# A change to a kernel

A Trainium2 kernel in raw Bass. Each change is traced through the code before it is run; then its result is given, and at the end why.

## The inputs

From the reference program:

~~~python
D_MODEL = 1024
BATCH = 1
SEQ = 512
DEPTH = 1
HG_HEADS = 8
HG_HEAD_DIM = 128
HG_WIDTH = HG_HEADS * HG_HEAD_DIM
HG_CHUNK = 64
LRU_WIDTH = D_MODEL
LRU_HEADS = 8
LRU_HEAD_DIM = LRU_WIDTH // LRU_HEADS
LRU_CONV = 4
LRU_C = 8.0
CONV_WIDTH = D_MODEL
CONV_KERNEL = 31
N_BRANCH = 3
D_FF = 2816
MIX_COLS = (4 * HG_WIDTH) + (2 * LRU_WIDTH) + (2 * CONV_WIDTH) + (N_BRANCH * D_MODEL)
_first_inputs = first_inputs
_narrow_inputs = first_inputs
GRID_W = 64
CTX_LEN = 256
A_HEADS = 8
A_HEAD_DIM = 64
D_A = A_HEADS * A_HEAD_DIM
LORA_W = 64
LORA_A = 64
LORA_G = 128
B_HEADS = 8
B_HEAD_DIM = 64
D_B = B_HEADS * B_HEAD_DIM
WIN_H = 8
WIN_W = 16
N_EXPERTS = 16
N_GROUPS = 4
EXPERTS_PER_GROUP = N_EXPERTS // N_GROUPS
TOP_K = 2
D_EXPERT = 512
RMS_EPS = 1e-6
GN_EPS = 64e-5
IN_SPLITS = (D_A, D_A, D_A, 2 * LORA_W, 2 * LORA_A, LORA_G, D_B, D_B, D_B, D_MODEL, D_MODEL)
IN_COLS = sum(IN_SPLITS)
IN_OFFSETS = tuple(int(o) for o in np.cumsum(IN_SPLITS)[:-1])
def setup_inputs(seed=0):
    out = dict(first_inputs(seed))
    for name, value in second_inputs(seed + 1).items():
        if name != "x":
            out[name + "_2"] = value
    return out
def setup_inputs(seed=0):
    import zlib
    import numpy as np
    out = dict(_drawn_inputs(seed))
    spreads = {}
    factors = {'cv_dw_b': 3.132,
     'cv_ln_g': 4.837,
     'cv_ln_b': 4.827,
     'ctx_2': 8.0,
     'c_ctx_2': 8.0,
     'mod_b_2': 8.0,
     'norm1_g_2': 8.0,
     'norm2_g_2': 37.686,
     'rw_w0_2': 43.512,
     'rw_w_lora_b_2': 64.0,
     'rw_a0_2': 64.0,
     'rw_a_lora_b_2': 64.0,
     'rw_k_k_2': 64.0,
     'rw_k_a_2': 64.0,
     'rw_r_k_2': 3.138,
     'rw_ln_g_2': 64.0,
     'rw_ln_b_2': 64.0,
     'na_q_g_2': 8.0,
     'na_k_g_2': 8.0,
     'na_rpb_2': 8.0,
     'proj_b_2': 7.306,
     'router_bias_2': 8.0}
    for name, (base, spread) in spreads.items():
        noise = np.random.default_rng([zlib.crc32(name.encode()), seed]).standard_normal(out[name].shape)
        drawn = base * np.exp(spread * noise) if base else spread * noise
        out[name] = jnp.asarray(drawn.astype(out[name].dtype))
    for name, factor in factors.items():
        out[name] = (out[name] * factor).astype(out[name].dtype)
    return out
~~~

## The kernel

This version passes the check below. Parts that the changes do not touch are left out, as marked.

~~~python
from contextlib import ExitStack
import numpy as np
import concourse.bass as bass
from concourse import mybir
ALU = mybir.AluOpType
ACT = mybir.ActivationFunctionType
AX = mybir.AxisListType
F32 = mybir.dt.float32
U32 = mybir.dt.uint32
F32R = mybir.dt.float32r
P = 128
T = 512
TC = 256
TA = T + TC
D = 1024
DT = D // P
FF = 2816
FT = FF // P
HEADS = 8
SLAB = 8
RING = 4
# ... lines 22 to 39 left out
NPAR = _at
# ... lines 41 to 44 left out
SLAB_AT = {}
_at = 0
for _n, _c in PARTS:
    SLAB_AT[_n] = _at
    _at += _c
N_SLABS = _at
SPLIT_AT = {}
# ... lines 52 to 54 left out
        SPLIT_AT[_n] = _at
        _at += _c
class Steps:
    def __init__(self, sem, names, base=0):
        self.sem, self.names, self.base = sem, names.split(), base
        assert len(set(self.names)) == len(self.names)
    def at(self, unit, name):
        return unit * len(self.names) + (self.base + self.names.index(name) + 1)
# ... lines 63 to 66 left out
        self.sem = sem
        self.value = {mark: n + 1 for n, mark in enumerate(marks)}
        assert len(self.value) == len(marks)
    def at(self, name, unit):
        return self.value[name, unit]
    def end(self):
        return len(self.value)
def hybrid_block_kernel(nc, stream, par, x_t, mod_w, c_rows, vbias, gate_w, masks, ctx_t, rpb, router_w, lora, experts, spill, gates_dram, xs_dram, ys_dram, out):
    ctx = ExitStack()
    with ctx:
        def sb(name, shape, dt=F32):
            return ctx.enter_context(nc.sbuf_tensor(name, shape, dt))
        def sem(name):
            return ctx.enter_context(nc.semaphore(name))
# ... lines 81 to 86 left out
        ring, ring_r = both_types("ring", [P, RING, SLAB, P])
        resid, resid_r = both_types("resid", [P, DT, T])
        xn, xn_r = both_types("xn", [P, DT, T])
        pv = sb("pv", [P, NPAR])
        negpv = sb("negpv", [P, 1])
        ones = sb("ones", [P, P])
# ... lines 93 to 107 left out
        hid_hi = part_of_mem("hid_hi", 0, [FT, T])
        hid_lo = part_of_mem("hid_lo", FT * T, [FT, T])
        ffn_xh = part_of_mem("ffn_xh", 2 * FT * T, [DT, T])
        whi = part_of_mem("whi", 61 * T, [RING, SLAB, P])
# ... lines 112 to 114 left out
        WHI = {"hv0": whi_h, "hq0": whi_h, "hv1": whi_h, "hgrn": whi_h, "lru": whi_h, "in2": whi2, "v2": whi2, "gates": whi2, "proj": whi3, "out2": whi3}
        y_hg, y_lru, merged = (big[:, i, :, :] for i in range(3))
        y_cv = mem[:, 45 * T:53 * T].rearrange("p (a t) -> p a t", t=T)
        xh1 = part_of_mem("xh1", 24 * T, [DT, T])
        gu = part_of_mem("gu", 52 * T, [2, T], F32)
        psum = ctx.enter_context(nc.psum_tensor("psum", [P, 8, T], F32))
        def col(name, i=0, n=1):
            a = PAR_AT[name]
            return pv[:, a + i:a + i + n] if isinstance(i, int) else pv[:, bass.ds(i + a, n)]
# ... lines 124 to 129 stand in the diff
        setup_v = Steps(sem("setup_dve"), "m t0 smx s1 lb omlb al u c sp0 sp1 sp2 sp3 sp4")
# ... lines 131 to 136 left out
        w_hi = sem("w_hi")
        w_lo = sem("w_lo")
        x_hi = sem("x_hi")
        x_lo = sem("x_lo")
        INPUT_AT = {name: DT * n for n, name in enumerate(("ffn1", "mix", "merged", "ffn2", "in2", "ctx", "merged2"))}
# ... lines 142 to 145 left out
        hid_ready = sem("hid_ready")
        ffo_ready = sem("ffo_ready")
        def slab(part, j, i=0, per=0):
            g = SLAB_AT[part] + j
            assert per % RING == 0
            return g % RING, (g // RING + 1 + i * (per // RING)) * 16
        def use_slab(pe, part, j, i=0, per=0):
            s, v = slab(part, j, i, per)
            pe.wait_ge(slab_in[s], v)
# ... lines 155 to 176 stand in the diff
                act.activation(xh[:, j, :], xn[:, j, :], ACT.Copy).then_inc(x_hi, 1)
        def x_lo_tile(dve, name, xh, j):
            dve.wait_ge(x_hi, INPUT_AT[name] + j + 1)
            dve.tensor_tensor(xn_r[:, j, :], xn[:, j, :], f(xh[:, j, :]), ALU.subtract).then_inc(x_lo, 1)
        def start_pool(pool):
            pool.memset(ones[:, :], 1.0).then_inc(const_ready, 1)
            pool.memset(ident[:, :], 0.0).then_inc(const_ready, 1)
            pool.memset(same_block[:, :, :], 0.0).then_inc(const_ready, 1)
            pool.memset(chunk_start, 1.0).then_inc(const_ready, 1)
            pool.memset(eps[:, 0:1], 1e-6).then_inc(const_ready, 1)
            pool.memset(eps[:, 1:2], 1e-5).then_inc(const_ready, 1)
            pool.memset(eps[:, 2:3], 0.0).then_inc(const_ready, 1)
            pool.memset(eps[:, 3:4], 64e-6).then_inc(const_ready, 1)
# ... lines 190 to 197 stand in the diff
            n += 2
            for li, L in enumerate(LEVELS):
                right = same_block[:, li, :].rearrange("p (b h c) -> p b h c", h=2, c=L)[:, :, 1, :]
                pool.memset(right, 1.0).then_inc(const_ready, 1)
                pool.wait_ge(const_ready, n + 1)
                pool.affine_select(out=right, in_=right, compare_op=ALU.is_ge, fill=0.0, base=0,
                                   pattern=[[-2 * L, P // (2 * L)], [0, L]], channel_multiplier=1).then_inc(const_ready, 1)
                pool.wait_ge(const_ready, n + 2)
                pool.affine_select(out=right, in_=right, compare_op=ALU.is_ge, fill=0.0, base=L - 1,
                                   pattern=[[2 * L, P // (2 * L)], [0, L]], channel_multiplier=-1).then_inc(const_ready, 1)
                n += 3
# ... lines 209 to 219 stand in the diff
                    sp.wait_ge(slab_used, i * RING + (r + 1 - RING))
                    sp.dma_start(ring[:, r, :, :], stream[i * RING + r]).then_inc(slab_in[r], 16)
            for g in range(last, N_SLABS):
                sp.wait_ge(slab_used, g + 1 - RING)
                sp.dma_start(ring[:, g % RING, :, :], stream[g]).then_inc(slab_in[g % RING], 16)
        def start_act(act):
            a, v = setup, setup_v
            act.wait_ge(v.sem, v.at(0, "t0"))
            act.activation(lb[:, 0, :], lb[:, 0, :], ACT.Exp).then_inc(a.sem, 1)
            act.wait_ge(v.sem, v.at(0, "al"))
            act.activation(lru_c[:, :], lru_c[:, :], ACT.Exp, scale=-1.0).then_inc(a.sem, 1)
            act.wait_ge(v.sem, v.at(0, "u"))
            act.activation(scr[:, 8:16], scr[:, 0:8], ACT.Ln).then_inc(a.sem, 1)
        def start_dve(dve):
            a, v = setup, setup_v
            dve.wait_ge(par_in, 16)
            lg = col("lb_logits", 0, DT)
            def step(ins, name):
                dve.wait_ge(v.sem, v.at(0, name))
            step(dve.tensor_copy(lb[:, 1, :], lg).then_inc(v.sem, 1), "m")
            dve.tensor_tensor(lb[:, 0, :], lg, lb[:, 1, :], ALU.subtract).then_inc(v.sem, 1)
            dve.wait_ge(a.sem, a.at(0, "e"))
            step(dve.reciprocal(lb[:, 1, :], lb[:, 0, :]).then_inc(v.sem, 1), "smx")
            step(dve.tensor_tensor(lb[:, 1, :], lb[:, 0, :], lb[:, 1, :], ALU.mult).then_inc(v.sem, 1), "s1")
            step(dve.tensor_tensor(lb[:, 0, :], lb[:, 1, :], lb[:, 1, :], ALU.subtract).then_inc(v.sem, 1), "lb")
            dve.tensor_scalar(lb[:, 1, :], lb[:, 0, :], -1.0, 1.0, ALU.mult, ALU.add).then_inc(v.sem, 1)
            lam = col("lambda", 0, DT)
            dve.scalar_tensor_tensor(lru_c[:, :], lam, -1.0, lam, ALU.mult, ALU.max).then_inc(v.sem, 1)
            dve.wait_ge(a.sem, a.at(0, "lnu"))
            step(dve.tensor_scalar(scr[:, 0:8], lru_c[:, :], 1.0, None, ALU.add).then_inc(v.sem, 1), "u")
            step(dve.scalar_tensor_tensor(scr[:, 16:24], scr[:, 0:8], -1.0, lru_c[:, :], ALU.add, ALU.subtract)
                 .then_inc(v.sem, 1), "c")
            step(dve.reciprocal(scr[:, 24:32], scr[:, 0:8]).then_inc(v.sem, 1), "sp0")
            step(dve.tensor_tensor(scr[:, 16:24], scr[:, 16:24], scr[:, 24:32], ALU.mult).then_inc(v.sem, 1), "sp1")
            dve.wait_ge(a.sem, a.at(0, "el"))
            step(dve.tensor_tensor(scr[:, 16:24], scr[:, 8:16], scr[:, 16:24], ALU.subtract).then_inc(v.sem, 1), "sp2")
# ... lines 256 to 261 stand in the diff
        def root(act, n):
# ... lines 263 to 265 left out
            act.wait_ge(std_ready, n + 1)
# ... lines 267 to 279 stand in the diff
            pe.wait_ge(sq_ready, DT * n + j + 1)
            ins = pe.matmul(psum[:, NORM_BANK[n], :], ones[:, :], squares(n)[:, j, :], start=j == 0, stop=j == DT - 1)
            if j == DT - 1:
# ... lines 283 to 289 stand in the diff
            dve.wait_ge(rstd_ready, n + 1)
# ... lines 291 to 301 stand in the diff
        mod_wb = [mem[:, (44 + 2 * b) * T:(46 + 2 * b) * T] for b in range(4)]
# ... lines 303 to 315 left out
        def mod_act(act, n):
            first, end = MOD_SPLIT[n], MOD_SPLIT[n + 1]
# ... lines 318 to 324 stand in the diff
            for m in range(first, end):
                g = m - first
                for s in mod_vectors(m):
                    t = mod_t[MOD_AT(m, s) % 2]
                    act.wait_ge(mod_mul, MOD_AT(m, s) + 1)
                    act.activation(t, t, ACT.Copy, accum_out=mraw[:, m, s:s + 1]).then_inc(mod_sum, 1)
# ... lines 331 to 334 left out
        def mod_products_dve(dve, n):
            before = MOD_AT(MOD_SPLIT[n], 0)
            for s in range(2):
                dve.wait_ge(mod_sum, before - 1 + s)
                dve.tensor_tensor(mod_c[:, s, :], mod_c[:, s, :], mod_t[s], ALU.mult).then_inc(mod_mul, 1)
            dve.wait_ge(mod_mul, before)
# ... lines 341 to 345 left out
                    dve.tensor_tensor(mod_t[at % 2], mod_wb[m % 4], mod_c[:, s, :], ALU.mult).then_inc(mod_mul, 1)
# ... lines 347 to 371 stand in the diff
                    out_slab(i * 4 + (2 + j), 2 + j, i, 4, False, False)
            for k in range(18, FT - 2):
                out_slab(k, k, 0, 0, False, False)
            for m in range(DT):
                for k in (FT - 2, FT - 1):
                    w = use_split(pe, part, k)
                    ins = product(pe, psum[:, m, :], w, m, hid_hi[:, k, :], hid_lo[:, k, :], False, k == FT - 1)
                    if m == DT - 1:
                        ins.then_inc(slab_used, 1)
# ... lines 381 to 385 left out
            norm_sum(pe, 2 * n + 1, DT - 1)
# ... lines 387 to 394 stand in the diff
                    split_hi(act, part, 2 * half + 2, i, 4)
                    split_hi(act, part, 2 * half + 3, i, 4)
                    act.wait_ge(slab_used, i * 4 + (SLAB_AT[part] + 2 * half + 2))
                    act.wait_ge(hid_ready, 2 * i + (base + half + 1))
                    act.activation(gu[:, half, :], psum[:, 2 * half, :], ACT.Sigmoid).then_inc(sig_ready, 1)
                    act.wait_ge(hraw_ready, 2 * i + (base + half + 1))
                    act.activation(hid_hi[:, 2 * i + half, :], gu[:, half, :], ACT.Copy).then_inc(hhi_ready, 1)
# ... lines 402 to 414 stand in the diff
                    dve.tensor_tensor(gu[:, half, :], gu[:, half, :], psum[:, 2 * half, :], ALU.mult).then_inc(sg_ready, 1)
                    dve.wait_ge(sg_ready, 2 * i + (base + half + 1))
                    dve.tensor_tensor(gu[:, half, :], gu[:, half, :], psum[:, 2 * half + 1, :], ALU.mult).then_inc(hraw_ready, 1)
                    dve.wait_ge(hhi_ready, 2 * i + (base + half + 1))
# ... lines 419 to 424 stand in the diff
                else:
                    dve.wait_ge(slab_used, SLAB_AT[f"ffn{n + 1}_out"] + FT)
                dve.scalar_tensor_tensor(resid[:, m, :], psum[:, m, :], 0.5, resid[:, m, :],
                                         ALU.mult, ALU.add).then_inc(resid_ready, 1)
        WU = lambda u, n=1: work[:, u * T:(u + n) * T]
        ql = WU(0, 7).rearrange("p (l t) -> p l t", l=7)
        kl = WU(7, 7).rearrange("p (l t) -> p l t", l=7)
# ... lines 432 to 438 left out
        hv = Steps(sem("hgrn_dve"), " ".join(f"dr{i} dl{i}" for i in range(7))
                   + " qd kd " + " ".join(f"qm{i} km{i}" for i in range(7))
# ... lines 441 to 452 stand in the diff
        def head_slab(h, n):
            return ("hgrn", 3 * h - 3 + n) if h else ("hq0", n)
        def halves(t, L):
# ... lines 456 to 472 stand in the diff
            for h in range(1, HEADS):
                for n in range(3):
                    split_lo(pool, *head_slab(h, n))
            for j in range(4):
                split_lo(pool, "lru", j)
# ... lines 478 to 495 stand in the diff
                w_high, w_low = use_split(pe, f"hv{g}", s)
                for c in range(4):
# ... lines 498 to 500 left out
                    for kk in range(2):
# ... lines 502 to 505 left out
                        ins = pe.matmul(psum[:, 4 + c, :], xn_r[:, k, at], w_high[:, cols, :], start=False, stop=k == DT - 1,
                                        skip_group_check=True)
                ins.then_inc(slab_used, 1)
        def proj_done(eng, h, n):
            part, j = head_slab(h, n - 1)
# ... lines 511 to 527 left out
        def hgrn_intra(pe, h):
# ... lines 529 to 547 left out
            pe.wait_ge(hv.sem, hv.at(h, "c7"))
# ... lines 549 to 554 left out
            if h + 2 < HEADS:
                hgrn_query(pe, h + 2)
            pe.wait_ge(ha.sem, ha.at(h, "osq"))
# ... lines 558 to 565 stand in the diff
            for h in range(HEADS - 2):
                hgrn_proj(pe, h + 1)
# ... lines 568 to 572 left out
        def hgrn_act(act):
            s = ha.sem
            act.sem_inc(s, ha.base - 11)
# ... lines 576 to 599 left out
            def head(h):
# ... lines 601 to 632 left out
# ... lines 633 to 641 stand in the diff
# ... lines 642 to 650 left out
        def hgrn_dve(dve):
            s = hv.sem
# ... lines 653 to 687 left out
            def head(h):
                last = h == HEADS - 1
                own = lambda name: dve.wait_ge(s, hv.at(h, name))
                dve.wait_ge(s, hv.at(h - 1, "dk"))
                for li, L in enumerate(LEVELS):
# ... lines 693 to 695 left out
                    dve.tensor_tensor(o_r, br, mid, ALU.subtract).then_inc(s, 1)
                    dve.tensor_tensor(ol, mid, bl, ALU.subtract).then_inc(s, 1)
                dve.wait_ge(ha.sem, ha.at(h, "EB"))
                dve.tensor_tensor(hqd, hq, hEB, ALU.mult).then_inc(s, 1)
# ... lines 700 to 706 stand in the diff
                    dve.tensor_tensor(halves(ql[:, li, :], L)[1], halves(hq, L)[1], er, ALU.mult).then_inc(s, 1)
                    dve.tensor_tensor(halves(kl[:, li, :], L)[0], halves(hk, L)[0], el, ALU.mult).then_inc(s, 1)
# ... lines 709 to 737 left out
# ... lines 738 to 743 stand in the diff
# ... lines 744 to 746 left out
        lxp = work[:, 0:520]
        acc_odd = work[:, 520:520 + T]
# ... lines 749 to 770 left out
# ... lines 771 to 777 stand in the diff
        ln_dve = Steps(sem("ln_dve"), "mu " + " ".join(f"c{j}" for j in range(DT)) + " "
# ... lines 779 to 786 stand in the diff
            pool.wait_ge(w_lo, SPLIT_AT["merge"] + 4)
            for j in range(4, 6 * DT):
                split_lo(pool, "merge", j)
                if j == 36:
                    pool.wait_ge(late, LATE * DT)
                    pool.dma_start(resid[:, :, :], spill).then_inc(mix_reloaded, 16)
            for j in range(DT):
                split_lo(pool, "mix_out", j)
        def lru_proj(pe, j, j0, i, gates=None):
            for bank, freed, who in ((0, "lx", la), (1, "lg", la), (2, "cu", lv), (3, "sb", la)):
                pe.wait_ge(who.sem, who.at(j - 1, freed))
# ... lines 798 to 827 left out
        def ln_var_pe(pe):
            for j in range(DT):
                pe.wait_ge(ln_act.sem, ln_act.at(0, f"q{j}"))
                ins = pe.matmul(psum[:, 7, :], ones[:, :], lnsq[:, j, :], start=j == 0, stop=j == DT - 1)
            ins.then_inc(ln_pe.sem, 1)
# ... lines 833 to 839 stand in the diff
                ahead = (lambda n: split_hi(act, "merge", n)) if last else (lambda n: split_hi(act, "lru", 4 + n, j, 4))
# ... lines 841 to 843 left out
                act.activation(lxp[:, 3:3 + T], psum[:, 0, :], ACT.Identity, bias=b(4)).then_inc(s, 1)
# ... lines 845 to 848 left out
                act.activation(lxb, lxp[:, 0:T], ACT.Identity, bias=pv[:, bass.ds(j + PAR_AT["lru_conv_b"], 1)],
                               scale=pv[:, bass.ds(j + PAR_AT["lru_conv_w"], 1)]).then_inc(s, 1)
# ... lines 851 to 894 left out
# ... lines 895 to 901 stand in the diff
                own = lambda name: dve.wait_ge(s, lv.at(j, name))
                tap = lambda name, t: pv[:, bass.ds(j + (PAR_AT[name] + t * DT), 1)]
                ahead = (lambda n: split_lo(dve, "merge", n)) if last else (lambda n: split_lo(dve, "lru", 4 + n, j, 4))
                ahead(0)
                dve.wait_ge(la.sem, la.at(j, "x0"))
                for t in range(1, 4):
                    if t > 1:
                        own(f"x{t - 1}")
                    dve.scalar_tensor_tensor(lxb, lxp[:, t:t + T], tap("lru_conv_w", t), lxb, ALU.mult, ALU.add).then_inc(s, 1)
# ... lines 911 to 1019 left out
        def merge_act(act):
# ... lines 1021 to 1025 left out
            def high(m):
# ... lines 1027 to 1052 left out
        def merge_dve(dve):
            def low(n, k, src):
# ... lines 1055 to 1135 left out
        def mod_norm_dve(dve, n, gain, shift):
# ... lines 1137 to 1141 left out
            def low(j):
# ... lines 1143 to 1215 left out
        def block2_pe(pe):
# ... lines 1217 to 1237 left out
            for s in range(4):
                w_high, w_low = use_split(pe, "v2", s)
                for tt in range(6):
                    at = slice(tt % 4 * P, tt % 4 * P + P)
                    high, low = (xh2, xn_r) if tt < 4 else (hch, hcl)
                    for kk in range(2):
# ... lines 1244 to 1247 left out
                        ins = pe.matmul(psum[:, tt, :], low[:, k, at], w_high[:, cols, :], start=False, stop=k == DT - 1,
                                        skip_group_check=True)
# ... lines 1250 to 1503 left out
        L = 64
# ... lines 1505 to 1511 left out
        bd = lambda v: v.rearrange("p (q t) -> p q t", q=4)
        both = lambda v: v.rearrange("p (d q t) -> p d q t", d=2, q=4)
        half = lambda v, d: bd(v[:, 4 * L * d:4 * L * (d + 1)])
# ... lines 1515 to 1520 left out
        st = [take(W8, "a") for _ in range(2)]
# ... lines 1522 to 1531 left out
        reset = take(4 * L, "a")
# ... lines 1533 to 1552 left out
            def at(self, c, n):
                return self.value[c, n]
# ... lines 1555 to 1570 left out
        kn_act = Steps(sem("keynorm_act"), "s0 s1 s2 s3 l0 l1 l2 l3 r0 r1 r2 r3")
# ... lines 1572 to 1578 stand in the diff
            if emits(c):
# ... lines 1580 to 1588 left out
        def rwkv_pool(pool):
# ... lines 1590 to 1599 stand in the diff
            pool.dma_start(wg, lora[:, 2, :].rearrange("p (a c) -> p a c", a=2)).then_inc(lora_in, 16)
            for c in range(NCH):
                for d in range(2):
                    if c:
                        pool.wait_ge(act_p.sem, act_p.at(c, f"sg{d}"))
                        pool.wait_ge(dve_p.sem, dve_p.at(c - 1, f"bt{d}"))
                        pool.tensor_tensor(half(tb, d), seq(None, c, d), bd(sgb[d][:, 4 * L:8 * L]), ALU.mult).then_inc(pool_p.sem, 1)
# ... lines 1607 to 1720 left out
        def rwkv_pe(pe):
# ... lines 1722 to 1855 left out
            for t in range(4):
                pe.wait_ge(kn_act.sem, kn_act.at(0, f"s{t}"))
                if KN_BANK[t] == 2:
# ... lines 1859 to 1865 stand in the diff
# ... lines 1866 to 1939 left out
        def rwkv_dve(dve):
# ... lines 1941 to 2043 left out
            for t in range(4):
                dve.wait_ge(kn_pe, t + 1)
# ... lines 2046 to 2052 stand in the diff
                dve.wait_ge(kn_act.sem, kn_act.at(0, f"r{t}"))
# ... lines 2054 to 2116 left out
        ybd = [bd(mem[:, 15 * TA + 2048 + n * 512:15 * TA + 2560 + n * 512]) for n in range(2)]
# ... lines 2118 to 2120 left out
        xa = Steps(sem("rwkv_out_act"), "sgl sq std g0 g1 g2 g3 " + " ".join(f"c{c}" for c in range(8)))
# ... lines 2122 to 2128 stand in the diff
        yrows = yacc.rearrange("p c q v -> p (c q) v")
# ... lines 2130 to 2165 left out
        def rwkv_out_dve(dve):
# ... lines 2167 to 2183 left out
                dve.tensor_tensor(bon[:, q, :], psum[:, 4 + q % 2, :], Z[:, 8 + q, 0:T], ALU.mult).then_inc(s, 1)
# ... lines 2185 to 2191 stand in the diff
                for h in range(2):
                    r = slice(64 * h, 64 * h + 64)
                    dve.tensor_tensor(ybd[c % 2][r, :, 64 - 64 * h:128 - 64 * h], yacc[r, c, :, :], gst[r, 3, 4 * c:4 * c + 4].unsqueeze(2).to_broadcast([64, 4, L]),
# ... lines 2195 to 2201 left out
        def rwkv_out_pool(pool):
# ... lines 2203 to 2209 stand in the diff
# ... lines 2210 to 2258 left out
        def merge2_act(act):
# ... lines 2260 to 2262 left out
            def high(m):
# ... lines 2264 to 2275 left out
        def merge2_dve(dve):
# ... lines 2277 to 2280 left out
            def low(m):
# ... lines 2282 to 2309 left out
        tri = shared_at(160, P)
# ... lines 2311 to 2337 left out
        router_pe = sem("router_pe")
# ... lines 2339 to 2345 stand in the diff
        rs = Steps(sem("router_dve"), "lg den score sel hi lo top mid lo1 sec grp best eqg pick mxg ing pen mul msel "
                   + " cut ".join(f"mx{n} eq{n} w{n} pk{n} oh{n}" for n in range(2)) + " chosen cs sum inv gate "
                   + "e128 iob pos cnt o1 o2 o3 cum t16 base rel ge m1 m2 slot sm sv sx gm gv ec es em ei")
# ... lines 2349 to 2418 left out
        def lo_part(dve, kind, b):
            for j in range(4):
                at = SLOT[kind] + j
                dve.wait_ge(e_hi, slab_number(kind, b, j) + 1)
                dve.tensor_tensor(er_r[:, at, :], er[:, at, :], f(eh[:, at, :]), ALU.subtract).then_inc(e_lo_dve, 1)
# ... lines 2424 to 2430 left out
            return eh[:, j, :], er_r[:, j, :]
# ... lines 2432 to 2441 stand in the diff
                pool.wait_ge(xt_ready, 2 * t + 2)
# ... lines 2443 to 2484 left out
        def moe_pe(pe):
# ... lines 2486 to 2490 left out
            for n in range(8):
# ... lines 2492 to 2498 left out
                for k in range(4):
                    ins = pe.transpose(psum[:, 2 + n % 4, k * P:(k + 1) * P], xn[:, 4 * (n % 2) + k, (n // 2) * P:(n // 2 + 1) * P],
# ... lines 2501 to 2507 stand in the diff
            for t in range(4):
                ins = pe.matmul(psum[:, 6, 0:E], ones[:, :], picked[:, t * E:(t + 1) * E], start=t == 0, stop=t == 3)
# ... lines 2510 to 2604 left out
        def router_dve(dve):
# ... lines 2606 to 2668 left out
            e128, cnt, over, cum, before, rel = r16[0:6]
# ... lines 2670 to 2766 left out
        def _(sp):
# ... lines 2768 to 2771 left out
        def _(pool):
# ... lines 2773 to 2777 left out
# ... lines 2778 to 2791 stand in the diff
        @block.tensor
        def _(pe):
# ... lines 2794 to 2801 left out
# ... lines 2802 to 2808 stand in the diff
# ... lines 2809 to 2857 left out
def lay_out(inputs):
    i = {k: np.asarray(v) for k, v in inputs.items()}
    parts = []
    def ffn(w_in, w_out):
# ... lines 2862 to 2865 left out
    mix = k_slabs(i["w_in_mix"][0]).reshape(11, DT, P, SLAB, P)
# ... lines 2867 to 2929 left out
~~~

## The check

Each version is built for the chip and then run in the instruction-level simulator with its race detector on. The run must end, and the outputs must be finite and agree with the reference within bounds. A version can fail by a data race, a semaphore race, a deadlock, NaN or inf, wrong values, a read of memory that it has not written, or a refusal by the build. The simulator fills memory that was never written with NaN and refuses most reads of bytes that still belong to an earlier tile. The race detector takes semaphore waits and drains, with what follows from them, as order. Queue order serves between TensorE's matmuls and transposes, except in the row-tile case below; on another engine it does not order a compute instruction's write after an earlier compute instruction's read, whatever the distance. It also counts as data races, when nothing orders them, two engines on one PSUM bank and 32-partition quadrant, reads included; two matmuls from different row tiles of one tiling mode into one bank and quadrant; and two Pool instructions in which different Q7 cores both read or both write the same 16 partitions, the cores being counted from each operand's start partition. A wait on an engine's compute instruction covers its earlier compute instructions. Most reads of SBUF or PSUM bytes last written under another tensor's name are refused, padding included.

## Change 1, to the kernel above

~~~diff
--- before.py
+++ after.py
@@ -124,6 +124,7 @@
         slab_in = [sem(f"slab_in{r}") for r in range(RING)]
         slab_used = sem("slab_used")
         x_in = sem("x_in")
+        x_tiles = [sem(f"x_tiles{n}") for n in range(4)]
         par_in = sem("par_in")
         const_ready = sem("const_ready")
         setup = Steps(sem("setup_act"), "e lnu el")
@@ -155,22 +156,38 @@
             return ring[:, s, :, :]
         def f(ap):
             return ap.bitcast(F32)
+        def high_of(part, j):
+            early = part == "hq0" and j < 2
+            return (whi if early else WHI.get(part, whi))[:, (SLAB_AT[part] + j) % RING, :, :]
         def split_hi(act, part, j, i=0, per=0):
             w = use_slab(act, part, j, i, per)
-            act.activation(WHI.get(part, whi)[:, (SLAB_AT[part] + j) % RING, :, :], w, ACT.Copy).then_inc(w_hi, 1)
+            act.activation(high_of(part, j), w, ACT.Copy).then_inc(w_hi, 1)
         def split_lo(pool, part, j, i=0, per=0):
             s = (SLAB_AT[part] + j) % RING
             pool.wait_ge(w_hi, i * per + (SPLIT_AT[part] + j + 1))
-            pool.tensor_tensor(ring_r[:, s, :, :], ring[:, s, :, :], f(WHI.get(part, whi)[:, s, :, :]), ALU.subtract).then_inc(w_lo, 1)
+            pool.tensor_tensor(ring_r[:, s, :, :], ring[:, s, :, :], f(high_of(part, j)), ALU.subtract).then_inc(w_lo, 1)
         def use_split(pe, part, j, i=0, per=0):
             s = (SLAB_AT[part] + j) % RING
             pe.wait_ge(w_lo, i * per + (SPLIT_AT[part] + j + 1))
-            return WHI.get(part, whi)[:, s, :, :], ring_r[:, s, :, :]
+            return high_of(part, j), ring_r[:, s, :, :]
         def product(pe, bank, w, b, x_hi_, x_lo_, start, stop):
             hi, lo = w
             pe.matmul(bank, lo[:, b, :], x_hi_, start=start, stop=False, skip_group_check=True)
             pe.matmul(bank, hi[:, b, :], x_hi_, start=False, stop=False, skip_group_check=True)
             return pe.matmul(bank, hi[:, b, :], x_lo_, start=False, stop=stop, skip_group_check=True)
+        def first_pair(pe, part, name, xh):
+            w = [use_split(pe, part, b) for b in range(2)]
+            for k in range(DT):
+                pe.wait_ge(x_hi, INPUT_AT[name] + k + 1)
+                for b, (high, low) in enumerate(w):
+                    pe.matmul(psum[:, b, :], low[:, k, :], xh[:, k, :], start=k == 0, stop=False, skip_group_check=True)
+                    pe.matmul(psum[:, b, :], high[:, k, :], xh[:, k, :], start=False, stop=False, skip_group_check=True)
+            for k in range(DT):
+                pe.wait_ge(x_lo, INPUT_AT[name] + k + 1)
+                for b, (high, low) in enumerate(w):
+                    ins = pe.matmul(psum[:, b, :], high[:, k, :], xn_r[:, k, :], start=False, stop=k == DT - 1, skip_group_check=True)
+                    if k == DT - 1:
+                        ins.then_inc(slab_used, 1)
         def x_hi_act(act, norms, xh):
             for j in range(DT):
                 act.wait_ge(xn_ready, DT * norms + j + 1)
@@ -190,8 +207,10 @@
             pool.memset(eps[:, 4:5], 64e-5).then_inc(const_ready, 1)
             pool.memset(eps[:, 5:6], 1e-12).then_inc(const_ready, 1)
             pool.memset(eps[:, 6:7], 0.5).then_inc(const_ready, 1)
-            pool.wait_ge(const_ready, 11)
-            n = 11
+        PLAIN = 11
+        def masks_pool(pool):
+            n = PLAIN
+            pool.wait_ge(const_ready, n)
             pool.memset(chunk_start.rearrange("p (c t) -> p c t", t=P)[:, :, 0:1], 0.0).then_inc(const_ready, 1)
             pool.affine_select(out=ident[:, :], in_=ident[:, :], compare_op=ALU.not_equal, fill=1.0, base=0,
                                pattern=[[-1, P]], channel_multiplier=1).then_inc(const_ready, 1)
@@ -209,11 +228,13 @@
             assert n == N_CONST, n
         N_CONST = 13 + 3 * len(LEVELS)
         def start_sync(sp):
-            sp.dma_start(pv[:, :], par).then_inc(par_in, 16)
-            sp.dma_start(resid[:, :, :], x_t).then_inc(x_in, 16)
+            for n in range(4):
+                sp.dma_start(resid[:, 2 * n:2 * n + 2, :], x_t[:, 2 * n:2 * n + 2, :]).then_inc(x_tiles[n], 16)
         def stream_sync(sp):
             for r in range(RING):
                 sp.dma_start(ring[:, r, :, :], stream[r]).then_inc(slab_in[r], 16)
+                if r == 0:
+                    sp.dma_start(pv[:, :], par).then_inc(par_in, 16)
             last = N_SLABS // RING * RING
             with sp.Fori(1, last // RING) as i:
                 for r in range(RING):
@@ -256,6 +277,7 @@
             step(dve.scalar_tensor_tensor(scr[:, 16:24], lam, 0.0, scr[:, 16:24], ALU.min, ALU.subtract)
                  .then_inc(v.sem, 1), "sp3")
             dve.tensor_scalar(lru_c[:, :], scr[:, 16:24], 8.0, None, ALU.mult).then_inc(v.sem, 1)
+        WARM = 10
         NORM_BANK = (7, 0, 0, 0, 7, 0)
         sq_last = mem[:, 61 * T:69 * T].rearrange("p (a t) -> p a t", t=T)
         squares = lambda n: sq_last if n == 5 else xn
@@ -267,13 +289,14 @@
             act.activation(std[:, :], std[:, :], ACT.Exp, scale=-0.5).then_inc(rstd_ready, 1)
         def norm_act(act, n, updates, ready=None, before=None):
             if not updates:
-                act.wait_ge(x_in, 16)
-                act.wait_ge(const_ready, N_CONST)
+                act.wait_ge(const_ready, PLAIN)
             for j in range(DT):
                 if before is not None:
                     before(j)
                 if updates:
                     act.wait_ge(ready or resid_ready, updates - DT + j + 1)
+                elif j % 2 == 0:
+                    act.wait_ge(x_tiles[j // 2], 16)
                 act.activation(squares(n)[:, j, :], resid[:, j, :], ACT.Square).then_inc(sq_ready, 1)
             root(act, n)
         def norm_sum(pe, n, j):
@@ -283,7 +306,9 @@
                 ins.then_inc(sum_ready, 1)
         def norm_pe(pe, n):
             if n == 0:
-                pe.wait_ge(const_ready, N_CONST)
+                pe.wait_ge(const_ready, PLAIN)
+                for _ in range(WARM):
+                    pe.matmul(psum[:, 0, 0:P], ones[:, :], ones[:, :], start=True, stop=True)
             for j in range(DT):
                 norm_sum(pe, n, j)
         def norm_dve(dve, n, gain, target, xh=None, name=None):
@@ -291,11 +316,9 @@
             for j in range(DT):
                 dve.scalar_tensor_tensor(target[:, j, :], resid[:, j, :], col(gain, j), std[:, :],
                                          ALU.mult, ALU.mult).then_inc(xn_ready, 1)
-                if xh is not None and j >= 2:
-                    x_lo_tile(dve, name, xh, j - 2)
             if xh is not None:
-                x_lo_tile(dve, name, xh, DT - 2)
-                x_lo_tile(dve, name, xh, DT - 1)
+                for j in range(DT):
+                    x_lo_tile(dve, name, xh, j)
         MOD_SPLIT = (0, 20, 48)
         MOD_BOTH = 2 * DT
         mraw = sb("mraw", [P, 48, 2])
@@ -318,7 +341,7 @@
             act.dma_start(mod_c, c_rows).then_inc(x_in, 16)
             for m in range(first, first + 4):
                 mod_load(act, m, n)
-            act.wait_ge(x_in, 16 * (n + 2))
+            act.wait_ge(x_in, 16 * (n + 1))
             act.wait_ge(hid_ready, 2 + (n + 1) * FT)
             for s in range(2):
                 act.activation(mod_t[s], mod_c[:, s, :], ACT.Sigmoid).then_inc(mod_sum, 1)
@@ -347,25 +370,36 @@
         def ffn_pe(pe, n):
             part = f"ffn{n + 1}_in"
             base = n * FT
-            with pe.Fori(0, FT // 2) as i:
-                for half in range(2):
-                    pe.wait_ge(hid_ready, 2 * i + (base + half + 1))
-                    for b in range(2):
-                        w = use_split(pe, part, 2 * half + b, i, 4)
-                        for k in range(DT):
-                            if half == 0 and b == 0:
-                                pe.wait_ge(x_lo, INPUT_AT[f"ffn{n + 1}"] + k + 1)
-                            ins = product(pe, psum[:, 2 * half + b, :], w, k, ffn_xh[:, k, :], xn_r[:, k, :],
-                                          k == 0, k == DT - 1)
-                        ins.then_inc(slab_used, 1)
+            def in_pair(i, half):
+                pe.wait_ge(hid_ready, 2 * i + (base + half + 1))
+                for b in range(2):
+                    w = use_split(pe, part, 2 * half + b, i, 4)
+                    for k in range(DT):
+                        ins = product(pe, psum[:, 2 * half + b, :], w, k, ffn_xh[:, k, :], xn_r[:, k, :],
+                                      k == 0, k == DT - 1)
+                    ins.then_inc(slab_used, 1)
+            pe.wait_ge(hid_ready, base + 1)
+            first_pair(pe, part, f"ffn{n + 1}", ffn_xh)
+            in_pair(0, 1)
+            with pe.Fori(1, FT // 2) as i:
+                in_pair(i, 0)
+                in_pair(i, 1)
             part = f"ffn{n + 1}_out"
             def out_slab(k, j, i, per, start, stop):
                 w = use_split(pe, part, j, i, per)
                 for m in range(DT):
                     ins = product(pe, psum[:, m, :], w, m, hid_hi[:, k, :], hid_lo[:, k, :], start, stop)
                 ins.then_inc(slab_used, 1)
-            pe.wait_ge(hid_ready, 2 + base + FT)
-            out_slab(0, 0, 0, 0, True, False)
+            def out_first():
+                w = use_split(pe, part, 0)
+                for m in (4, 5, 6, 7, 0, 1, 2, 3):
+                    if m == 0:
+                        pe.wait_ge(hid_ready, 2 + base + FT - 1)
+                    if m == 2:
+                        pe.wait_ge(hid_ready, 2 + base + FT)
+                    ins = product(pe, psum[:, m, :], w, m, hid_hi[:, 0, :], hid_lo[:, 0, :], True, False)
+                ins.then_inc(slab_used, 1)
+            out_first()
             out_slab(1, 1, 0, 0, False, False)
             with pe.Fori(0, 4) as i:
                 for j in range(4):
@@ -387,8 +421,6 @@
         def ffn_act(act, n):
             base = n * FT
             part = f"ffn{n + 1}_in"
-            split_hi(act, part, 0)
-            split_hi(act, part, 1)
             x_hi_act(act, 2 * n, ffn_xh)
             with act.Fori(0, FT // 2) as i:
                 for half in range(2):
@@ -402,13 +434,19 @@
             mod_act(act, n)
         def ffn_pool(pool, n):
             part = f"ffn{n + 1}_in"
-            with pool.Fori(0, 3 * FT // 4) as i:
+            split_lo(pool, part, 0)
+            split_lo(pool, part, 1)
+            pool.wait_ge(w_lo, SPLIT_AT[part] + 4)
+            with pool.Fori(1, 3 * FT // 4) as i:
                 for j in range(4):
                     split_lo(pool, part, j, i, 4)
             for j in range(3 * FT // 4 * 4, 3 * FT):
                 split_lo(pool, part, j)
         def ffn_dve(dve, n):
             base = n * FT
+            dve.wait_ge(w_lo, SPLIT_AT[f"ffn{n + 1}_in"] + 2)
+            split_lo(dve, f"ffn{n + 1}_in", 2)
+            split_lo(dve, f"ffn{n + 1}_in", 3)
             with dve.Fori(0, FT // 2) as i:
                 for half in range(2):
                     dve.wait_ge(sig_ready, 2 * i + (base + half + 1))
@@ -419,6 +457,8 @@
                     dve.tensor_tensor(hid_lo[:, 2 * i + half, :], gu[:, half, :], f(hid_hi[:, 2 * i + half, :]),
                                       ALU.subtract).then_inc(hid_ready, 1)
             mod_products_dve(dve, n)
+            if n == 0:
+                start_dve(dve)
             for m in range(DT):
                 if m < DT - 1:
                     dve.wait_ge(ffo_ready, (DT - 1) * n + m + 1)
@@ -441,12 +481,12 @@
                    + " c0 c1 S1 S2 S3 c2 c3 c4 c5 c6 c7 qh gh z lf t1 zc lf2 kh B dk y1 y2")
         hv.base = len(hv.names)
         hv_done = sem("hgrn_values")
-        hz_ready = sem("hgrn_zeros")
+        filled = sem("pool_fills")
+        FILLS = {"zero_row": 1, "levels": 3, "lru": 5, "state": 7, "reset": 8, "ybd": 10, "tri_ones": 11, "tri": 12}
         vb_in = sem("vb_in")
         vb = shared[:, 11 * P:11 * P + D]
         tick = sb("tick", [P, 1])
         zero_row = sb("zero_row", [P, D])
-        zero_ready = sem("zero_ready")
         xs_zeroed = sem("xs_zeroed")
         mix_spilled = sem("mix_spilled")
         mix_reloaded = sem("mix_reloaded")
@@ -456,17 +496,19 @@
             v = t.rearrange("p (b h c) -> p b h c", h=2, c=L)
             return v[:, :, 0, :], v[:, :, 1, :]
         def hgrn_pool(pool):
+            for j in range(2):
+                split_lo(pool, "hq0", j)
+            masks_pool(pool)
             pool.dma_start(vb, vbias).then_inc(vb_in, 16)
-            pool.memset(zero_row[:, :], 0.0).then_inc(zero_ready, 1)
-            pool.wait_ge(zero_ready, 1)
+            pool.memset(zero_row[:, :], 0.0).then_inc(filled, 1)
+            pool.wait_ge(filled, FILLS["zero_row"])
             pool.dma_start(xs_dram.rearrange("(b p) d -> p b d", p=P),
                            zero_row[:, :].unsqueeze(1).to_broadcast([P, NB + 1, D])).then_inc(xs_zeroed, 16)
             pool.wait_ge(resid_ready, DT)
-            for j in range(3):
-                split_lo(pool, "hq0", j)
             pool.dma_start(spill, resid[:, :, :]).then_inc(mix_spilled, 16)
-            pool.memset(ql, 0.0).then_inc(hz_ready, 1)
-            pool.memset(kl, 0.0).then_inc(hz_ready, 1)
+            pool.memset(ql, 0.0).then_inc(filled, 1)
+            pool.memset(kl, 0.0).then_inc(filled, 1)
+            pool.wait_ge(w_lo, SPLIT_AT["hq0"] + 3)
             for g in range(2):
                 for j in range(4):
                     split_lo(pool, f"hv{g}", j)
@@ -478,18 +520,14 @@
         def hgrn_product(pe, bank, h, n):
             w = use_split(pe, *head_slab(h, n))
             for k in range(DT):
-                if h == 0 and n == 0:
-                    pe.wait_ge(x_lo, INPUT_AT["mix"] + k + 1)
                 ins = product(pe, psum[:, bank, :], w, k, xh1[:, k, :], xn_r[:, k, :], k == 0, k == DT - 1)
             ins.then_inc(slab_used, 1)
         def hgrn_query(pe, h):
-            if h:
-                pe.wait_ge(hv.sem, hv.at(h - 2, "qh"))
+            pe.wait_ge(hv.sem, hv.at(h - 2, "qh"))
             hgrn_product(pe, 0, h, 0)
         def hgrn_proj(pe, h):
             for bank, freed in ((1, "gh"), (2, "z")):
-                if h:
-                    pe.wait_ge(hv.sem, hv.at(h - 2, freed))
+                pe.wait_ge(hv.sem, hv.at(h - 2, freed))
                 hgrn_product(pe, bank, h, bank)
         def hgrn_values(pe, g):
             for s in range(4):
@@ -558,8 +596,9 @@
             pe.matmul(psum[:, 5, :], ones[:, :], ho, start=True, stop=True).then_inc(hi.sem, 1)
         def hgrn_pe(pe):
             pe.sem_inc(hi.sem, hi.base)
-            hgrn_query(pe, 0)
-            hgrn_proj(pe, 0)
+            pe.wait_ge(const_ready, N_CONST)
+            first_pair(pe, "hq0", "mix", xh1)
+            hgrn_product(pe, 2, 0, 2)
             hgrn_values(pe, 0)
             hgrn_values(pe, 1)
             hgrn_query(pe, 1)
@@ -633,9 +672,8 @@
                 act.activation(ho, psum[:, 5, :], ACT.Ln, bias=eps[:, 0:1], scale=1.0 / P).then_inc(s, 1)
                 act.wait_ge(s, ha.at(h, "lnss"))
                 act.activation(ho, ho, ACT.Exp, scale=-0.5).then_inc(s, 1)
-            for n in range(3):
-                split_hi(act, *head_slab(0, n))
             x_hi_act(act, 1, xh1)
+            split_hi(act, "hq0", 2)
             for j in range(4):
                 split_hi(act, "hv0", j)
             gate(0, 1)
@@ -700,7 +738,7 @@
                 dve.wait_ge(ha.sem, ha.at(h, "Ekd"))
                 dve.tensor_tensor(hkd, hkd, hk, ALU.mult).then_inc(s, 1)
                 if h == 0:
-                    dve.wait_ge(hz_ready, 2)
+                    dve.wait_ge(filled, FILLS["levels"])
                 for li, L in enumerate(LEVELS):
                     dve.wait_ge(ha.sem, ha.at(h, "E0" if li < 4 else "E1"))
                     el, er = halves(dl[:, li, :], L)
@@ -738,6 +776,9 @@
                 dve.scalar_tensor_tensor(ho, psum[:, 4, :], col("hg_norm"), ho, ALU.mult, ALU.mult).then_inc(s, 1)
                 own("y1")
                 dve.tensor_tensor(y_hg[:, h, :], ho, hgl[h % 2], ALU.mult).then_inc(s, 1)
+            dve.wait_ge(w_lo, SPLIT_AT["hq0"] + 2)
+            split_lo(dve, "hq0", 2)
+            dve.wait_ge(const_ready, N_CONST)
             query(0, 1)
             gate(0, 1)
             forget(0, 3)
@@ -771,7 +812,6 @@
         lv = Steps(sem("lru_dve"), "x1 x2 x3 cu g2 g3 " + " ".join(f"v{t}" for t in range(MID))
                    + " ix w " + " ".join(f"v{t}" for t in range(MID, EARLY)) + " vs u h yl")
         lv.base = len(lv.names)
-        l_zero = sem("lru_zeros")
         gw_in = sem("gate_w_in")
         ln_pe = Steps(sem("ln_pe"), "mu var")
         ln_act = Steps(sem("ln_act"), " ".join(f"q{j}" for j in range(DT)) + " lnv rstd " + " ".join(f"s{j}" for j in range(DT)))
@@ -779,8 +819,8 @@
                        + " ".join(f"n{j}" for j in range(DT)) + " " + " ".join(f"y{j}" for j in range(DT)))
         def lru_pool(pool):
             pool.wait_ge(hv.sem, hv.end(HEADS))
-            pool.memset(lxp[:, 0:3], 0.0).then_inc(l_zero, 1)
-            pool.memset(acc_odd[:, 0:1], 0.0).then_inc(l_zero, 1)
+            pool.memset(lxp[:, 0:3], 0.0).then_inc(filled, 1)
+            pool.memset(acc_odd[:, 0:1], 0.0).then_inc(filled, 1)
             with pool.Fori(0, DT) as j:
                 pool.wait_ge(lp.sem, lp.at(j - 1, "i"))
                 pool.dma_start(gwt, gate_w[:, j, :, :]).then_inc(gw_in, 16)
@@ -833,7 +873,7 @@
         def lru_act(act):
             s = la.sem
             act.sem_inc(s, la.base)
-            act.wait_ge(l_zero, 2)
+            act.wait_ge(filled, FILLS["lru"])
             def channels(j, last):
                 b = lambda n: pv[:, bass.ds(j + (PAR_AT["b_mix"] + n * DT), 1)]
                 done = lambda n: act.wait_ge(slab_used, j * 4 + (SLAB_AT["lru"] + n))
@@ -895,7 +935,7 @@
         def lru_dve(dve):
             s = lv.sem
             dve.sem_inc(s, lv.base)
-            dve.wait_ge(l_zero, 2)
+            dve.wait_ge(filled, FILLS["lru"])
             dve.wait_ge(mix_spilled, 16)
             dve.wait_ge(w_lo, SPLIT_AT["lru"] + 4)
             def channels(j, last):
@@ -1572,7 +1612,6 @@
         kn_dve = Steps(sem("keynorm_dve"), "k0 k1 k2 k3 w0 w1 w2 w3 m0 m1 m2 m3 n0 n1 n2 n3 f0 f1 f2 f3")
         kn_pe = sem("keynorm_pe")
         KN_BANK = (0, 4, 6, 2)
-        rz = sem("rwkv_zeros")
         gates_in = [sem(f"gates_in{b}") for b in range(2)]
         lora_in = sem("lora_in")
         def first_token(c, d):
@@ -1590,10 +1629,10 @@
             pool.wait_ge(na_a.sem, na_a.end())
             pool.wait_ge(na_p.sem, na_p.end())
             pool.wait_ge(na_d.sem, na_d.end())
-            pool.memset(st[0], 0.0).then_inc(rz, 1)
-            pool.memset(reset, 1.0).then_inc(rz, 1)
-            pool.wait_ge(rz, 2)
-            pool.memset(bd(reset)[:, :, 0:1], 0.0).then_inc(rz, 1)
+            pool.memset(st[0], 0.0).then_inc(filled, 1)
+            pool.memset(reset, 1.0).then_inc(filled, 1)
+            pool.wait_ge(filled, FILLS["state"])
+            pool.memset(bd(reset)[:, :, 0:1], 0.0).then_inc(filled, 1)
             for n in range(2):
                 pool.wait_ge(gate_stored[n], 16 * DT)
             pool.dma_start(xn[:, :, :], gates_dram[:, 1::2, :]).then_inc(gates_in[1], 16)
@@ -1859,7 +1898,7 @@
                     W(dve_p, 0, "t1")
                 pe.matmul(psum[:, KN_BANK[t], :], same_head, knt[:, t, 0:T], start=True, stop=True)
                 pe.matmul(psum[:, KN_BANK[t] + 1, 0:TC], same_head, knt[:, t, T:TA], start=True, stop=True).then_inc(kn_pe, 1)
-            pe.wait_ge(rz, 3)
+            pe.wait_ge(filled, FILLS["reset"])
             pe.wait_ge(kn_dve.sem, kn_dve.end(1))
             alone(pair_AT(0), ALL, pe_m)
             alone(pair_A(0), ALL, pe_m)
@@ -2046,7 +2085,7 @@
                 dve.tensor_scalar(knt[:, t, 0:T], psum[:, KN_BANK[t], :], 1e-12, None, ALU.max).then_inc(s, 1)
             for t in range(4):
                 dve.tensor_scalar(knt[:, t, T:TA], psum[:, KN_BANK[t] + 1, 0:TC], 1e-12, None, ALU.max).then_inc(s, 1)
-            dve.wait_ge(rz, 3)
+            dve.wait_ge(filled, FILLS["reset"])
             decay_half(0, 0)
             decay_half(0, 1)
             for t in range(4):
@@ -2122,7 +2161,6 @@
         xd = Steps(sem("rwkv_out_dve"), "sum mu cen var " + " ".join(f"p{q} r{q} b{q}" for q in range(4)) + " is "
                    + " ".join(f"ya{c} yb{c}" for c in range(8)) + " f0 f1 f2 f3")
         xe = Steps(sem("rwkv_out_pe"), "g0 g1 g2 g3 b0 b1 b2 b3 " + " ".join(f"t{c}" for c in range(8)))
-        xz = sem("ybd_zero")
         gate_a = part_of_mem("gate_a", 57 * T, [DT, T], F32)
         ye = Steps(sem("rwkv_ya"), "y")
         ysq = res_f[:, T:T + 2048].rearrange("p (n v) -> p n v", v=L)
@@ -2185,7 +2223,7 @@
             dve.wait_ge(xa.sem, xa.at(0, "std"))
             dve.reciprocal(gst[:, 3, :], gst[:, 2, :]).then_inc(s, 1)
             own("is")
-            dve.wait_ge(xz, 2)
+            dve.wait_ge(filled, FILLS["ybd"])
             for c in range(8):
                 if c >= 2:
                     dve.wait_ge(xe.sem, xe.at(0, f"t{c - 2}"))
@@ -2203,7 +2241,7 @@
             pool.wait_ge(dve_s.sem, dve_s.end())
             pool.dma_start(gate_a[:, :, :], gates_dram[:, 0::2, :]).then_inc(gates_in[0], 16)
             for n in range(2):
-                pool.memset(ybd[n], 0.0).then_inc(xz, 1)
+                pool.memset(ybd[n], 0.0).then_inc(filled, 1)
         merged2 = mem[:, 0:DT * T].rearrange("p (m t) -> p m t", t=T)
         gs = mem[:, DT * T:DT * T + 4 * T].rearrange("p (b s t) -> p b s t", b=2, s=2)
         m2d = Steps(sem("merge2_dve"), "a b s")
@@ -2339,7 +2377,6 @@
         logits_out = sem("router_logits")
         router_act = sem("router_act")
         rank_pe = sem("rank_pe")
-        tri_ready = sem("tri_ready")
         xt_pe = sem("xt_pe")
         xt_ready = sem("xt_ready")
         scattered = sem("scattered")
@@ -2432,10 +2469,10 @@
         def moe_pool(pool):
             pool.wait_ge(ye.sem, 4)
             pool.dma_start(rw, router_w).then_inc(router_in, 16)
-            pool.memset(tri, 1.0).then_inc(tri_ready, 1)
-            pool.wait_ge(tri_ready, 1)
+            pool.memset(tri, 1.0).then_inc(filled, 1)
+            pool.wait_ge(filled, FILLS["tri_ones"])
             pool.affine_select(out=tri, in_=tri, compare_op=ALU.is_ge, fill=0.0, base=-1,
-                               pattern=[[1, P]], channel_multiplier=-1).then_inc(tri_ready, 1)
+                               pattern=[[1, P]], channel_multiplier=-1).then_inc(filled, 1)
             pool.wait_ge(rs.sem, rs.at(0, "sx"))
             pool.wait_ge(xs_zeroed, 16)
             for t in range(4):
@@ -2501,7 +2538,7 @@
                                        ident[:, :])
                 ins.then_inc(xt_pe, 1)
             pe.wait_ge(rs.sem, rs.at(0, "chosen"))
-            pe.wait_ge(tri_ready, 2)
+            pe.wait_ge(filled, FILLS["tri"])
             pe.matmul(psum[:, 1, 0:64], tri, picked, start=True, stop=False, skip_group_check=True)
             for t in range(1, 4):
                 pe.matmul(psum[:, 1, t * E:64], ones[:, :], picked[:, 0:64 - t * E], start=False, stop=t == 3, skip_group_check=True)
@@ -2778,14 +2815,15 @@
             block2_pool(pool)
         @block.scalar
         def _(act):
-            start_act(act)
             norm_act(act, 0, 0)
             ffn_act(act, 0)
-            norm_act(act, 1, 8)
+            start_act(act)
+            norm_act(act, 1, 8, before=lambda j: split_hi(act, "hq0", j - 2) if j in (2, 3) else None)
             hgrn_act(act)
             lru_act(act)
             merge_act(act)
-            norm_act(act, 2, 16, before=lambda j: split_hi(act, "mix_out", j + 4) if j < 4 else None)
+            norm_act(act, 2, 16, before=lambda j: split_hi(act, "mix_out", j + 4) if j < 4 else
+                     split_hi(act, "ffn2_in", j - 6) if j >= 6 else None)
             ffn_act(act, 1)
             mod_and_norms_act(act)
             block2_act(act)
@@ -2802,7 +2840,9 @@
         @block.vector
         def _(dve):
             dve.sem_inc(hid_ready, 2)
-            start_dve(dve)
+            for j in range(2):
+                dve.tensor_copy(high_of("ffn1_in", j), use_slab(dve, "ffn1_in", j)).then_inc(w_hi, 1)
+            dve.wait_ge(par_in, 16)
             norm_dve(dve, 0, "norm_ffn1", xn, ffn_xh, "ffn1")
             ffn_dve(dve, 0)
             norm_dve(dve, 1, "norm_mix", xn, xh1, "mix")
~~~

### Trace

1. Hunks in order.
- Adds `x_tiles[0..3]`.
- `high_of` puts `hq0` slabs 0 and 1 in `whi`; adds `first_pair` (banks 0, 1).
- Splits `masks_pool` off; PLAIN=11.
- `x_t` goes in four DMAs; `par` goes after slab 0.
- Adds WARM matmuls (bank 0); `norm_act` waits per tile; `norm_dve` runs all xn before x_lo.
- `mod_act` waits `x_in` 16*(n+1).
- `ffn_pe`: first pair peeled, `out_first`; `ffn_act` loses splits 0 and 1; Pool does lo 0 and 1, DVE lo 2 and 3.
- `start_dve` moves into `ffn_dve(0)`, `start_act` after `ffn_act(0)`.
- Six fill semaphores become `filled` with FILLS.
- `hgrn_pool`, `hgrn_pe`, `hgrn_act`, `hgrn_dve` reorder `hq0`; `hgrn_pe` and `hgrn_dve` wait N_CONST.
- ACT makes ffn2_in highs in norm 2; DVE makes ffn1_in highs 0 and 1.

2. Input. Could a tile of `resid` be read early? ACT at j=0,2,4,6 waits `x_tiles[j // 2]` at 16, one DMA per semaphore, covering tiles 2n and 2n+1. DVE reads `resid` after `rstd_ready`, which ACT raises after all four waits. `pv` is first read after `dve.wait_ge(par_in, 16)`. For `x_in`, the visible increments left are `act.dma_start(mod_c, c_rows)`, one per n: 16 then 32, matching 16*(n+1). Hidden users of `x_in`, if any, are not printed.

3. Constants. Plain memsets: ones, ident, same_block, chunk_start, seven eps = 11. Norm 0 needs only ones and eps, so PLAIN suffices for ACT and PE. `masks_pool` waits 11, adds 2 to reach 13, then three per level; its waits n+1 and n+2 fit, ending at N_CONST. PE waits N_CONST at the head of `hgrn_pe`, DVE before `query(0, 1)`. ACT no longer waits it directly; no printed ACT line reads a mask.

4. WARM writes `psum[:, 0, 0:P]` from `ones`, fp32 on both sides, start and stop set. Bank 0 is next written by `first_pair` with start at k=0, also PE. Nobody reads between. Norm 0's sum is in bank 7.

5. ffn1 high splits. DVE copies slabs 0 and 1 after `use_slab`, raising `w_hi` to 1 and 2. Could ACT's slab 2 raise it out of turn? ACT first passes `x_hi_act`, waiting `xn_ready` that DVE raises after its copies. So increments 1 and 2 precede ACT's third, and Pool's waits 1 and 2 have one meaning. DVE copy from SBUF to the rounded type is legal; DVE already writes such outputs.

6. Low splits. Pool gives `w_lo` +1 and +2; DVE waits +2, then does slabs 2 and 3, which need `w_hi` +3 and +4; Pool waits +4, then loops i=1..15 (slabs 4..63), then 64 and 65. Totals stay 66 and are ordered. Cycle? ACT splits 2 and 3 at i=0, half 0, before its wait on `slab_used` 2; PE's first pair needs x_lo, which DVE finishes before its splits. Nothing waits back. For the middle trip i=5, half 0: ACT splits 22 and 23, needing slabs 18 and 19 used, as before.

7. `first_pair`. The first pass waits only `x_hi`; are banks 0 and 1 free? For hq0, bank 0 held norm 1's sum, which ACT reads in `root` before its `x_hi` increments. Bank 1 was last read by DVE's resid add, before `xn_ready`, on which `x_hi` waits. For ffn2 the same chain holds (NORM_BANK[2]=0). The second pass waits `x_lo` per k. Each bank gets start at its low k=0 matmul and stop at the last k. Slab increments come b=0 then b=1, two in total, as before.

8. `norm_dve`. `x_lo_tile` overwrites `xn_r[:, j]` in place after `x_hi` j+1, which follows ACT's read and, through `xn_ready`, DVE's own write. This holds with all xn writes first.

9. `out_first` writes banks 4 to 7 with no `hid_ready` wait. It reads unit 0's hidden tile; the last `in_pair`, i=10, half 1, waited base+22, so 20 units are finished. Bank 7's norm sum was read before `x_hi`. At m=0 the wait base+23 means unit 20 (banks 0, 1) is finished; at m=2, base+24 covers unit 21 (banks 2, 3). The DVE increment closes each unit's reads.

10. Moved setup. DVE runs `start_dve` after `mod_products_dve`; ACT reaches `start_act` after `mod_act`, whose products DVE has already issued. ACT's waits t0, al, u alternate with DVE's e, el, lnu as before. PE waits on neither. DVE's later norm 1 waits `rstd_ready`, which depends on its own `resid_ready`, so `lb` and `lru_c` are finished before hgrn. Where `scr` lives is left out.

11. hq0 in norm 1. The Pool order shows hq0 following ffn1 in the split count; if the stream likewise, slabs are 66, 67, 68 in slots 2, 3, 0. Slab 66 arrives after 63 uses, i.e. ffn1_out 18, before PE's final m loop, so ACT's `before` at j=2 is not circular; slab 67 needs out 19, also before it. Slot 2 of `whi` was last read for out 18, closed by `slab_used`. Slab 68 needs out 20, used at m=7; ACT splits it after `x_hi_act`, past that point.

12. hq0 lows: Pool +1, +2, DVE +3, Pool waits +3 before hv0. ACT's hv0 splits need hq0 slabs used; PE gets x_lo from `norm_dve`, masks from Pool, slab 2's low from DVE. Pool's `resid_ready` DT precedes. No cycle.

13. Does something overwrite `whi` (61T to 69T) while the first pair reads it? `ql` and `kl` are `work` units 0 to 13, memset by Pool without waiting for PE. The base of `work` is left out. hgrn evacuations of banks 0 and 1 follow `proj_done`; a write following slab 0's use alone could meet bank 1's last matmul reading slot 3, but their addresses are in left-out lines. No printed line shows an overlap. The earlier ACT mod work is covered for the memsets by Pool's wait on `w_hi` for hq0.

14. ffn2 highs: at j=6 and 7 ACT splits slabs 0 and 1, after mix_out 4 to 7 at j=0..3, so `w_hi` keeps its order. Each needs the slab four before it used; with ffn2_in following mix_out those are mix_out 4 and 5, and PE needs no square beyond j=5 for them as far as printed.

15. `filled`: zero_row 1; ql, kl 3; lxp, acc_odd 5; st, reset 7; reset column 8; ybd 10; tri 11, 12. All are Pool increments in program order, and each reader waits the matching number. Six semaphores go, five come.

16. Weighing: every visible count, bank and wait closes. The riskiest new access is the first pair's read of hq0 in `whi` during hgrn's start; slot reuse is closed by `slab_used`, while the overlap with `work` rests on unseen addresses. If it failed, a data race there would be likeliest. The forecast is a pass.

Verdict before the run: it passes the check (chance of passing: 69 in 100).

### Result

The version passed the check. It also gave the right result on a Trainium2 chip.

## Why change 1 passed

A near version failed with a semaphore race:

~~~text
SemaphoreRace: DVE (I-18773) increments semaphore 121:w_lo from 2 to 3 and is not ordered after PE (I-4680)'s wait for it >= 1, which can be met by Pool (I-1106) (incremented it to 1) and also by this update: on hardware the wait may pass after either.
~~~

From that version to this one:

~~~diff
--- before.py
+++ after.py
@@ -445,4 +445,5 @@
         def ffn_dve(dve, n):
             base = n * FT
+            dve.wait_ge(w_lo, SPLIT_AT[f"ffn{n + 1}_in"] + 2)
             split_lo(dve, f"ffn{n + 1}_in", 2)
             split_lo(dve, f"ffn{n + 1}_in", 3)
@@ -776,4 +777,5 @@
                 own("y1")
                 dve.tensor_tensor(y_hg[:, h, :], ho, hgl[h % 2], ALU.mult).then_inc(s, 1)
+            dve.wait_ge(w_lo, SPLIT_AT["hq0"] + 2)
             split_lo(dve, "hq0", 2)
             dve.wait_ge(const_ready, N_CONST)
~~~

The easiest place to break is `w_lo`. Pool and DVE already shared it, DVE through `split_lo` in `lru_dve` after its wait for `SPLIT_AT["lru"] + 4`; this change adds DVE increments for ffn1, ffn2 and hq0. Pool runs `split_lo(pool, part, 0)` and `split_lo(pool, part, 1)`, taking it to 1 and 2 for ffn1; DVE then does slabs 2 and 3. DVE's own wait inside `split_lo` is on `w_hi`, and ACT can split slabs 2 and 3 into free ring slots without Pool having finished its lows. So `w_hi` alone does not put DVE's increment after Pool's.

The line that orders them is `dve.wait_ge(w_lo, SPLIT_AT[f"ffn{n + 1}_in"] + 2)`. Its mate, `dve.wait_ge(w_lo, SPLIT_AT["hq0"] + 2)`, does the same for the mix input. In the other direction Pool waits `SPLIT_AT[part] + 4` and `SPLIT_AT["hq0"] + 3` before it goes on.

The near version lacks both DVE waits. The message names DVE's increment from 2 to 3 as unordered after PE's wait for `>= 1`, which Pool's increment to 1 met. That is the ffn1 site. The hq0 site was not reported separately; no version with only one of the two waits is shown.

The rule, from the check and the message: an increment that a `>=` wait does not count but could also be met by must be ordered after that wait or after the increments that the wait counted. With the DVE wait, DVE's increments follow Pool's; the pass shows the detector accepts PE's waits then.

The trace in hindsight. The forecast was right. Step 6 decided it, quoting DVE's wait for +2 and Pool's for +4; step 12 names Pool's wait for hq0 but leaves out DVE's wait for +2, the second line the near version lacks. Neither step says what the DVE wait prevents: a third increment ordered neither after PE's wait for 1 nor after Pool's increment to 1. Step 10 misorders DVE's waits: the code has e, lnu, el, not e, el, lnu; the alternation with ACT still holds. Steps 10 to 14 rested in part on left-out lines: where `scr` and `work` lie, and the stream order. The result settles step 13's doubt for the detector: no race was reported on `whi` against `work`.

To carry over. When a second engine begins to increment a counting semaphore, check that its first increment waits for the other engine's last one, or comes after every wait that it could otherwise meet, and the reverse at the hand-back; a wait on another semaphore, here `w_hi`, need not give that order.
